# A change to a kernel

A Trainium2 kernel in Tile. Each change is traced through the code before it is run; then its result is given, and at the end why.

## The inputs

From the reference program:

~~~python
D_MODEL = 1024
BATCH = 1
SEQ = 256
DEPTH = 1
MIX_WIDTH = D_MODEL
HEAD_DIM = 64
SWA_Q_HEADS = 8
SWA_KV_HEADS = 2
SWA_GROUP = SWA_Q_HEADS // SWA_KV_HEADS
WINDOW = 128
BLOCK = 128
DIFF_HEADS = 4
DIFF_VDIM = 2 * HEAD_DIM
Q_BLOCK = 128
SWA_Q_COLS = SWA_Q_HEADS * HEAD_DIM
SWA_KV_COLS = SWA_KV_HEADS * HEAD_DIM
DIFF_QK_COLS = DIFF_HEADS * 2 * HEAD_DIM
DIFF_V_COLS = DIFF_HEADS * DIFF_VDIM
IN_COLS = SWA_Q_COLS + 2 * SWA_KV_COLS + 2 * DIFF_QK_COLS + DIFF_V_COLS
SWA_OUT = SWA_Q_HEADS * HEAD_DIM
DIFF_OUT = DIFF_HEADS * DIFF_VDIM
MEM_LEN = 256
CROSS_HEADS = 4
CROSS_HEAD_DIM = D_MODEL // CROSS_HEADS
D_FF = 4 * D_MODEL
ROPE_THETA = 10000.0
NORM_EPS = 1e-5
DEPTH_2 = 2
D_FF_2 = 2816
N_EVEN = (DEPTH_2 + 1) // 2
N_ODD = DEPTH_2 // 2
N_ADA = 9
EPS = 1e-6
NEG_INF = -1e30
CONV_WIDTH = 512
CONV_GROUPS = 8
CONV_TAPS = 3
MLA_HEADS = 8
MLA_NOPE = 64
MLA_ROPE = 32
MLA_V = 64
Q_LORA = 256
KV_LORA = 128
HY_IN = 3 * CONV_WIDTH + Q_LORA + KV_LORA + MLA_ROPE
def setup_inputs(seed=0):
    out = dict(first_inputs(seed))
    for name, value in second_inputs(seed + 1).items():
        if name != "x":
            out[name + "_2"] = value
    return out
def setup_inputs(seed=0):
    import zlib
    import numpy as np
    out = dict(_drawn_inputs(seed))
    spreads = {}
    factors = {'g_mix': 3.006,
     'sinks': 7.919,
     'lambda_q1': 3.711,
     'lambda_k2': 8.0,
     'g_diff': 4.324,
     'g_cross': 8.0,
     'g_mem': 8.0,
     'g_mlp': 3.185,
     'g_final': 2.747,
     'norm_g_2': 5.022,
     'final_g_2': 8.43,
     'hy_q_norm_2': 60.353,
     'hy_kv_norm_2': 64.0,
     'nsa_cmp_pe_2': 57.976,
     'nsa_gate_b_2': 64.0,
     'nsa_cmp_w1_2': 3.115}
    for name, (base, spread) in spreads.items():
        noise = np.random.default_rng([zlib.crc32(name.encode()), seed]).standard_normal(out[name].shape)
        drawn = base * np.exp(spread * noise) if base else spread * noise
        out[name] = __import__('jax').numpy.asarray(drawn.astype(out[name].dtype))
    for name, factor in factors.items():
        out[name] = (out[name] * factor).astype(out[name].dtype)
    return out
~~~

## The kernel

This version passes the check below. Parts that the changes do not touch are left out, as marked.

~~~python
import math
from collections import deque
from contextlib import ExitStack
import numpy as np
import concourse.bass as bass
import concourse.tile as tile
from concourse import mybir
import concourse._compat as _compat
def _warn_once_fixed(msg, *args, **kwargs):
    pass
_compat.warn_once_per_call_stack = _warn_once_fixed
_compat.log.warn_once_per_call_stack = _warn_once_fixed
F = mybir.dt.float32
R = mybir.dt.float32r
# ... lines 15 to 17 left out
OP = mybir.AluOpType
AX = mybir.AxisListType
P = 128
S = 256
D = 1024
KD = D // P
# ... lines 24 to 29 left out
LEAD = 1
HY = 14
NS = 20
# ... lines 33 to 39 stand in the diff
WARM = 13
ADA_FROM = 24
ADA_TO = 90
def _tiles(w):
    K, M = w.shape
    return w.reshape(K // P, P, M // P, P).transpose(0, 2, 1, 3)
def _units(seq):
    T, _, n = seq.shape
    per = 2048 // n
    assert T % per == 0
    u = seq.reshape(T // per, per, P, n).transpose(0, 2, 1, 3)
    return np.ascontiguousarray(u).reshape(T // per, P, per * n)
def pack_pairs(w):
    t = _tiles(w)
    K, M = t.shape[:2]
# ... lines 55 to 77 left out
def layout(i):
# ... lines 79 to 96 left out
    cv = g("w_ckv")[0][:, D:]
# ... lines 98 to 150 left out
def constants():
# ... lines 152 to 164 left out
    kz = np.zeros((P, 32))
# ... lines 166 to 180 left out
    join = lambda xs: np.ascontiguousarray(np.concatenate([x.astype(np.float32) for x in xs], 1))
# ... lines 182 to 184 left out
        self.at, o = {}, 0
# ... lines 186 to 197 left out
        self.fn, self.unit, self.sub, self.raw, self.late, self.more = fn, unit, sub, raw, late, more
# ... lines 199 to 223 left out
class Kernel:
    def __init__(self, tc, ctx, dram, out):
        self.tc, self.nc, self.dram, self.out = tc, tc.nc, dram, out
        pool = lambda n, b, **k: ctx.enter_context(tc.tile_pool(name=n, bufs=b, **k))
        self.const = pool("const", 1)
        self.work = pool("work", 2)
        self.gp = pool("gp", GP)
        self.rawp = pool("rawp", RAW_BUFS)
# ... lines 232 to 240 stand in the diff
        return self.work.tile(shape or [P, S], dt, name=name, tag="t", bufs=9)
    def c(self, name, shape, dt=F):
        return self.const.tile(shape, dt, name=name, tag=name)
    def ps(self, name, shape, tag, bufs=2, dt=F):
        return self.psum.tile(shape, dt, name=name, tag=tag, bufs=bufs)
    def otile(self):
        return self.ps("o", [P, S], "O")
    def act(self, out, in_, func=AF.Copy, **k):
        if func in (AF.Exp, AF.Silu, AF.Sqrt, AF.Sin):
            self.now = func
        return self.nc.scalar.activation(out, in_, func, **k)
# ... lines 252 to 261 left out
    def scaled(self, n, out, in_, scale):
        if n:
# ... lines 264 to 281 stand in the diff
            if s.unit is not None and s.unit not in self.index:
                self.index[s.unit] = len(entries)
                entries.append([(nreg + LEAD, 0) if s.raw else (nreg, 1), s.unit, s.raw, []])
                nreg += not s.raw
            if s.sub is not None:
                e = self.index[s.unit]
                self.subs.append((e, len(entries[e][3])))
                entries[e][3].append(s.sub)
        self.order = sorted(range(len(entries)), key=lambda e: entries[e][0])
        self.entries = entries
        self.live, self.raws, self.next_dma = 0, {}, 0
# ... lines 293 to 300 left out
            t = self.rawp.tile([P, 2048], F, name="raw", tag="raw")
# ... lines 302 to 309 left out
    def pump(self, must, ahead=SPLIT_AHEAD):
        while self.next_split <= must + ahead and self.next_split < len(self.subs):
# ... lines 312 to 317 left out
            hi = self.hp.tile([P, 1024], R, name="whi", tag="whi")
            lo = self.hp.tile([P, 1024], R, name="wlo", tag="wlo")
# ... lines 320 to 338 left out
    def run(self, steps):
        self.stream_init(steps)
        s_i = -1
        for s in steps:
# ... lines 343 to 350 left out
            elif s.sub is not None:
# ... lines 352 to 357 left out
                s.fn(*self.parts.pop(s_i))
                if s.lazy:
                    self.pump(s_i, SPLIT_AHEAD + 1 - s.lazy)
            else:
# ... lines 362 to 368 stand in the diff
        def done(pr, ps, behind=True):
            if st is not None and "rbs" not in st:
                st.setdefault("wait", []).append(lambda: done(pr, ps))
            elif pr == head - 1 and behind:
                st["behind"] = lambda: done(pr, ps, False)
            elif pr < head:
                t = [self.g("un") for _ in range(2)]
                b = [self.w("unb", [P, 1], bufs=4) for _ in range(2)]
                for m in range(2):
                    self.nc.vector.tensor_reduce(b[m], ps[m][:, S:S + 2], AX.X, OP.add)
                    self.nc.vector.tensor_tensor(t[m], ps[m][:, :S], st["rbs"], OP.mult)
                    if not biased:
                        self.act(t[m], t[m], AF.Identity, bias=b[m])
                if biased:
                    biased(pr, t, b)
                else:
                    evac(pr, Two(*t))
            else:
                evac(pr, ps)
        for s0 in range(0, total, sub_tiles):
            def fn(hi, lo, s0=s0):
                for t in range(s0, min(s0 + sub_tiles, total)):
                    pr, r = divmod(t, 2 * kc)
# ... lines 392 to 411 stand in the diff
            steps.append(Step(fn, (name, unit0 + u), (o, o + min(sub_tiles, total - s0) * P)))
        return steps
    def singles(self, name, x, kc, evac, early=False):
        steps, state = [], {}
        order = early_order(kc, KD) if early else [(m, k) for m in range(KD) for k in range(kc)]
        for s0 in range(0, KD * kc, 8):
            def fn(hi, lo, s0=s0):
                for t in range(s0, s0 + 8):
                    m, k = order[t]
                    if k == 0:
                        if early and m < KD // 2:
                            if m % 2 == 0:
# ... lines 424 to 434 stand in the diff
            steps.append(Step(fn, (name, u), (o, o + 1024)))
        for n, s in enumerate(steps[-2:]):
            s.lazy, s.quiet = n + 1, True
        return steps
    def rowsteps(self, name, x, width, evac, unit0=0, nk=8, kk=4, sub_k=2, tags=("mm", "mm")):
        steps, state = [], {}
        for k0 in range(0, nk, sub_k):
            def fn(hi, lo, k0=k0):
                if k0 == 0:
                    state["ps"] = [self.ps("mm", [P, 512], t) for t in tags]
                last = k0 + sub_k == nk
                ks = range(k0, k0 + sub_k)
# ... lines 447 to 454 stand in the diff
            steps.append(Step(fn, (name, unit0 + u), (r * width, (r + sub_k) * width)))
        return steps
    def norm_part(self, st, c, n, xc, gain, dst=None):
# ... lines 458 to 464 stand in the diff
            if i == n - 1 or "first" in st:
                self.flush()
        if c in st.get("keep", ()):
            st["xg", c] = self.g("xg")
            nc.gpsimd.tensor_scalar(st["xg", c], xc, gain(c), None, op0=OP.mult)
        gains = st.get("two")
        for key in ("", "2") if gains else ("",):
            sq = self.t("sq")
            if key:
                self.act(sq, xc, AF.Square, scale=gains(c))
            elif st.get("first") and c % 2:
                nc.vector.tensor_mul(sq, xc, xc)
            else:
                self.act(sq, xc, AF.Square)
            if i == n - 1:
                st["last" + key] = sq
            elif i == 0:
# ... lines 482 to 490 left out
    def norm_sum(self, st, width, eps, tag="O", table=None):
        nc = self.nc
        two = "two" in st
        ps = self.ps("ssum", [P, 4], tag)
# ... lines 495 to 521 left out
    def along(self, out, by):
        for tb in range(2):
            self.mm(out[:, tb * P:tb * P + P], by[:, tb:tb + 1].to_broadcast([P, P]), self.eye)
    def norm_bc(self, st, scale=1.0):
        rb = self.ps("rb", [P, S], "S")
        self.along(rb, st["by"])
        st["rbs"] = self.g("rbs") if st.get("own") else self.w("rbs", [P, S], bufs=1)
        self.act(st["rbs"], rb, scale=scale)
        for f in st.pop("wait", ()):
            f()
    def norm_apply(self, st, gain, shift, c0, c1):
        nc = self.nc
        last = None
        for c in range(c0, c1):
            t = self.t("nt")
            if ("xg", c) in st:
# ... lines 538 to 544 stand in the diff
                nc.vector.scalar_tensor_tensor(*last, op0=OP.add, op1=OP.subtract)
# ... lines 546 to 552 stand in the diff
        quiet = lambda xs: [setattr(x, "quiet", True) for x in xs]
        n1 = Step(lambda: self.norm_sum(st, width, eps, table=table))
        n2 = Step(lambda: self.norm_bc(st))
# ... lines 556 to 564 left out
        at = 2 if head == 2 else 3
        st["shift"] = shift
        if "two" not in st and head == 2:
            st["keep"] = range(KD)
        def times_gain():
            for c in range(KD):
                st["xg", c] = self.g("xg")
                self.nc.gpsimd.tensor_scalar(st["xg", c], self.x[:, c, :], gain(c), None, op0=OP.mult)
        out = gs[:1] + [n1] + ([Step(times_gain)] if head == 3 else []) + gs[1:at] + [n2] + gs[at:e - 1]
        out += [ap[0]] + gs[e - 1:e] + [ap[1], Step(behind)] + list(after) + gs[e:]
        quiet(gs[:e + 2])
        return out
# ... lines 577 to 589 stand in the diff
        steps = []
        M = self.M[l]
        def piece(s, q, n):
            kk, b = divmod(n, 2)
            k = 2 * q + kk
            def fn(raw):
                if k == 0 and b == 0:
                    st["acc", s] = self.w("adacc", [P, D], bufs=2)
                half = st["acc", s][:, b * 512:(b + 1) * 512]
                src = raw[:, n * 512:(n + 1) * 512]
                scale = self.sc[:, k:k + 1]
                if k == 0:
                    self.act(half, src, scale=scale)
                elif k in ADA_DVE:
                    nc.vector.scalar_tensor_tensor(half, src, scale, half, op0=OP.mult, op1=OP.add)
                else:
                    self.act(src, src, scale=scale)
                    nc.gpsimd.tensor_tensor(half, half, src, OP.add)
# ... lines 608 to 614 stand in the diff
                        self.mm(ps[32 * g:32 * g + 32, :], self.Z, st["acc", s][:, jh * 512:(jh + 1) * 512])
                n = P if r < 4 else 64
# ... lines 617 to 620 left out
        def post(r):
            def fn():
# ... lines 623 to 629 stand in the diff
                    if s > 8:
                        continue
                    for jh in range(2):
                        g = (2 * s + jh) % 4
                        nc.vector.tensor_add(M[:, s, 4 * jh:4 * jh + 4], tp[:, :, 32 * g],
                                             self.ada_b[:, l, s, 4 * jh:4 * jh + 4])
                    if s in (1, 4, 7):
                        nc.vector.scalar_tensor_tensor(M[:, s, :], M[:, s, :], 1.0, self.norm_g[:, l, s // 3, :],
                                                       op0=OP.add, op1=OP.mult)
                    elif s in (2, 8):
                        nc.vector.tensor_scalar(M[:, s, :], M[:, s, :], 0.5, None, op0=OP.mult)
            return fn
        for s in range(9):
            for q in range(4):
                steps.append([piece(s, q, n) for n in range(4)])
# ... lines 645 to 648 left out
    def with_ada(self, steps):
        units = self.ada_steps(0) + self.ada_steps(1)
        loud = [n for n, s in enumerate(steps) if s.sub is not None and not s.quiet]
        lo, hi = ADA_FROM, len(loud) - ADA_TO
# ... lines 653 to 664 left out
    def scores(self, q, kz, tag="S", mask="caus"):
        ps = self.ps("sc", [P, 3, P], tag)
        if mask == "caus":
            self.mm(ps[:, 0:3:2, :], self.identb, self.mask[:, 0:3:2, :], start=True, stop=False)
        else:
            self.mm(ps, self.identb, self.mask, start=True, stop=False)
        self.mm(ps[:, 0, :], q[:, :P], kz[:, :P], start=False, stop=True)
        self.mm(ps[:, 1:3, :], q[:, P:], kz, start=False, stop=True)
        return ps
    def softmax(self, ps, sink=None, factor=None, roomy=False):
        nc = self.nc
        nm = self.w("nm", [P, 2], bufs=4)
        ps0, ps1 = ps[:, 0, :], ps[:, 1:3, :].rearrange("p a b -> p (a b)")
        nc.vector.tensor_reduce(nm[:, 0:1], ps0, AX.X, OP.max, negate=True)
        nc.vector.tensor_reduce(nm[:, 1:2], ps1, AX.X, OP.max, negate=True)
# ... lines 680 to 686 stand in the diff
        sm = self.w("sm", [P, 2], bufs=4)
        self.act(p[0], ps0, AF.Exp, bias=nm[:, 0:1], accum_out=sm[:, 0:1])
        self.act(p[1], ps1, AF.Exp, bias=nm[:, 1:2], accum_out=sm[:, 1:2])
        se = None
        if sink is not None:
            se = self.w("se", [P, 2], bufs=4)
            self.act(se, nm, AF.Exp, bias=self.sinks[:, sink:sink + 1])
        return p, sm, se, factor
    def inv_sum(self, sm, se, factor):
        nc = self.nc
        if se is not None:
            nc.vector.tensor_add(sm, sm, se)
        r = self.w("r", [P, 2], bufs=4)
        nc.vector.reciprocal(r, sm)
        if factor is not None:
# ... lines 702 to 710 left out
        ps = self.ps("pT", [P, 3, P], "T")
# ... lines 712 to 719 left out
    def rope(self, ps, C, Sn, perm, scale=None, tag="S"):
        raw = self.g("ra")
        self.act(raw, ps)
        def fin(outs):
            nc = self.nc
            rot = self.ps("rot", [P, S], tag)
            self.mm(rot, perm, raw)
            t1 = self.t("rt1")
            t2 = self.t("rt2")
            for t, a, b in ((t1, raw, C), (t2, rot, Sn)):
                if scale is None:
# ... lines 731 to 733 left out
            for rows, dst in outs:
                nc.vector.tensor_add(dst, t1[rows], t2[rows])
        return fin
    def tables_times(self, n, rbs, scale=None):
        out = [self.g("tab") for _ in range(2)]
        for t, a in zip(out, self.tab[n]):
            if scale is None:
                self.nc.vector.tensor_tensor(t, a, rbs, OP.mult)
            else:
# ... lines 743 to 755 stand in the diff
        self.nc.gpsimd.memset(t[z], 0.0)
        return t
    def load_consts(self):
# ... lines 759 to 761 left out
        self.x = self.c("x", [P, KD, S])
# ... lines 763 to 767 left out
        for c in range(2, KD, 2):
# ... lines 769 to 793 left out
    def late_loads(self):
        nc = self.nc
        rowp = self.c("rowp", [P, ROWP.size])
        self.posi = [self.g("posi", I32) for _ in range(2)]
        nc.sync.dma_start(self.posi[0], self.dram["pos"][:, 0, :])
# ... lines 799 to 802 left out
        for n, e in ((0, 384), (384, 640), (640, 896)):
            t = self.w("mtmp", [P, 384], tag="p", bufs=4)
# ... lines 805 to 811 stand in the diff
    def late_consts(self):
        nc = self.nc
# ... lines 814 to 876 left out
    def first_block(self):
        nc = self.nc
        steps = [Step(self.load_consts)]
        st = {}
        xs = lambda c: self.x[:, c, :]
        gcol = lambda n: (lambda c: self.col(n)[:, c:c + 1])
        st["first"] = True
        st0 = st
        def first_part():
            for c in range(KD):
                self.norm_part(st0, c, KD, xs(c), gcol("g_mix"), self.h_dst0)
# ... lines 888 to 890 left out
        self.h_dst0 = self.h_dst()
        steps.append(Step(first_part))
# ... lines 893 to 905 stand in the diff
            if pr == 0:
                pend["tab"] = self.tables_times(0, st0["rbs"])
                pend[0, 0] = self.rope(ps[:, 0, :], *pend["tab"], self.perm64)
                vt = self.t("vat")
                nc.vector.tensor_tensor(vt, ps[:, 1, :], st0["rbs"], OP.mult)
                pend["v"] = vt
            else:
                for m in range(2):
                    pend[pr, m] = self.rope(ps[:, m, :], *pend["tab"], self.perm64, 0.125 if pr < 5 else None)
        def fin_in(pr):
# ... lines 916 to 922 stand in the diff
                    for tb in range(2):
                        nc.tensor.transpose(tp[:, tb, :], vt[:, tb * P:tb * P + P], self.eye)
                    va[0] = self.g("va")
                    self.copy(va[0], tp.rearrange("p a b -> p (a b)"))
                    return
                for m in range(2):
                    if pr < 3:
                        t = qr[2 * (pr - 1) + m] = self.g("qr")
                        outs = [(al, t)]
                    elif pr < 5:
                        t = qd[2 * (pr - 3) + m] = self.g("qd")
                        outs = [(al, t)]
                    else:
                        hd = 2 * (pr - 5) + m
                        for n in range(2):
                            kd[hd, n] = self.zeroed("kd", n)
# ... lines 939 to 951 left out
        for pr in range(2, 7):
# ... lines 953 to 996 left out
        def dN(hd):
            def fn():
# ... lines 999 to 1002 left out
                p1 = self.scale_p(*df.pop((hd, 1)))
# ... lines 1004 to 1011 left out
        def dP(hd):
            def fn():
# ... lines 1014 to 1022 left out
                od = dall["o"][hd]
# ... lines 1024 to 1032 left out
        def dM():
            s = dall["s"]
            nc.vector.reciprocal(s, dall["r"])
            for hd in range(4):
                od = dall["o"][hd]
# ... lines 1038 to 1040 left out
        def dO(hd):
            def fn():
                tp = self.ps("odT", [P, 2, P], "T")
                od = dall["o"][hd]
# ... lines 1045 to 1054 left out
        ck, cv = {}, {}
        def evac_ck(pr, ps):
            for m in range(2):
                ck[2 * pr + m] = self.g("ck")
                nc.vector.tensor_tensor(ck[2 * pr + m], ps[:, m, :], stm["rbs"], OP.mult)
        def evac_cv(half):
            def fn(tb, ps):
                for n in range(2):
                    t = cv[tb, 2 * half + n] = self.g("cv")
                    self.scaled(n, t, ps[:, n * S:(n + 1) * S], stm["rr"][:, tb:tb + 1])
            return fn
        def residual(st, gate, gain, plain=False):
# ... lines 1067 to 1076 stand in the diff
        steps += merge(rest + self.pairs("w_ck", hms, KD, evac_ck, npairs=4), att)
        csteps = []
# ... lines 1079 to 1085 stand in the diff
        def evac_cq(pr, ps):
            for m in range(2):
                t = cq[2 * pr + m] = self.g("cq")
                nc.vector.scalar_tensor_tensor(t, ps[:, m, :], 1.0 / 16, stc["rbs"], op0=OP.mult, op1=OP.mult)
        cqs = self.pairs("w_cq", h, KD, evac_cq, npairs=4, st=stc)
        xa = {}
        def xS(hd, tb):
            def fn():
                ps = self.ps("sc", [P, S], "S")
                for n in range(2):
                    self.mm(ps, cq[2 * hd + n][:, tb * P:tb * P + P], ck[2 * hd + n], start=n == 0, stop=n == 1)
                nm = self.w("nm", [P, 2], bufs=4)
                nc.vector.tensor_reduce(nm[:, 0:1], ps, AX.X, OP.max, negate=True)
                p = self.w("p", [P, 3 * P], bufs=4)
                sm = self.w("sm", [P, 2], bufs=4)
# ... lines 1101 to 1106 left out
        def xT(hd):
            def fn():
                tp = self.ps("pT", [P, 2, S], "T")
# ... lines 1110 to 1137 left out
        stu = {}
        outs = self.singles("w_co", osrc, KD, residual(stu, None, gcol("g_mlp")), True)
        steps += xatt[2:-2] + merge(outs[:2], xatt[-2:]) + outs[2:]
# ... lines 1141 to 1155 stand in the diff
            st["two"] = gcol("g_final")
            g2 = self.c("g2", [P, KD])
            nc.vector.tensor_mul(g2, self.col("g_final"), M[:, 1, :])
            st["gain"] = lambda c: g2[:, c:c + 1]
        steps += self.normed(stu, mlp, eps=1e-5)
        steps.append(Step(two))
        steps += self.singles("w_down", gsrc, 32, residual(st, None, lambda c: st["gain"](c)))
        self.st = st
        def keep_x(c):
            def fn():
# ... lines 1166 to 1168 left out
                nc.vector.scalar_tensor_tensor(xs(c), xs(c), self.col("g_final")[:, c:c + 1], st["rb1"],
                                               op0=OP.mult, op1=OP.mult)
            return Step(fn, late=2 + c)
        self.keep_x = [keep_x(c) for c in range(KD)]
        return steps
    def ff(self, l, f):
        st, nc = self.st, self.nc
        M = self.M[l]
        s0 = 0 if f == 0 else 6
        first, last = (l, f) == (0, 0), (l, f) == (1, 1)
        gain = lambda c: st["gain"](c) if first else M[:, s0 + 1, c:c + 1]
        nxt = {(0, 0): lambda c: self.M[0][:, 4, c:c + 1], (0, 1): lambda c: self.M[1][:, 1, c:c + 1],
               (1, 0): lambda c: self.M[1][:, 4, c:c + 1],
# ... lines 1182 to 1200 stand in the diff
        steps += self.singles(f"w2_{l}{f}", self.gsrc, 22,
                              self.residual(self.st, lambda m: M[:, s0 + 2, m:m + 1], nxt, plain=last))
        return steps
    def hybrid(self):
        st, nc = self.st, self.nc
        M = self.M[0]
        xs = lambda c: self.x[:, c, :]
        h = self.h_src()
        z, y, cqn, ckvn = {}, {}, {}, {}
        stq, stk = {"own": True}, {"own": True}
        pend, q, kz, v = {}, {}, {}, {}
        def evac_z(pr, ps):
            for m in range(2):
# ... lines 1214 to 1220 left out
                elif i == 3:
                    pend["kr"] = self.rope(src, *self.tab[1], self.permM)
                else:
                    c, b = divmod(i - 4, 3)
                    if b == 0:
# ... lines 1226 to 1232 stand in the diff
                        a = self.t("ca")
                        cw = lambda j: self.col("conv")[:, 4 * j + c:4 * j + c + 1]
                        nc.vector.tensor_scalar(a, vp, cw(2), None, op0=OP.mult)
                        for j in (1, 2):
# ... lines 1237 to 1245 stand in the diff
            t = self.g("krr")
            pend.pop("kr")([(slice(0, P), t)])
            for hd in range(8):
# ... lines 1249 to 1258 stand in the diff
        small = lambda: (self.norm_sum(stq, 256, 1e-6), self.norm_sum(stk, 128, 1e-6, "S", AF.Exp))
        def bc():
            self.norm_bc(stq, scale)
            self.norm_bc(stk)
            pend["tab"] = self.tables_times(1, stq["rbs"])
# ... lines 1264 to 1267 left out
        def evac_q(pr, ps):
            if pr == 0:
                q.update({hd: self.g("q") for hd in range(8)})
            for m in range(2):
                if pr == 0:
                    pend[m] = self.rope(ps[:, m, :], *pend["tab"], self.permM, tag="SO"[m])
                else:
                    for e in range(2):
                        rows = slice(64 * e, 64 * e + 64)
                        nc.vector.tensor_tensor(q[4 * pr - 4 + 2 * m + e][0:64], ps[rows, m, :], stq["rbs"][rows],
                                                OP.mult)
        def fin_q(m):
            return Step(lambda: pend.pop(m)([(slice(32 * j, 32 * j + 32), q[4 * m + j][64:96]) for j in range(4)]),
                        late=0.9)
        def evac_k(pr, ps):
            for m in range(2):
# ... lines 1284 to 1297 stand in the diff
        ukv.append(Step(fn_v, ("hy_ukv", 0), (512, 1024)))
        uq = self.pairs("hy_uq", qsrc, 2, evac_q, npairs=3, tags=("mm", "T"))
        steps += uq[:1] + [fin_q(0), fin_q(1)] + zr[:1] + uq[1:] + zr[1:2] + ukv
        at, sw = [], {}
        def mS(hd):
            def fn():
                ps = self.scores(q[hd][0:96], kz[hd][0:96])
# ... lines 1305 to 1314 left out
        def mP(hd):
            def fn():
# ... lines 1317 to 1320 left out
                self.pv(sw["o"][64 * e:64 * e + 64, :], vv(0), vv(1), sw.pop(hd))
                if e == 1:
# ... lines 1323 to 1329 stand in the diff
        steps += merge(at[:-HY], zr[2:]) + merge(at[-HY:], outs[:2]) + outs[2:]
        return steps
    def nsa(self):
        st, nc = self.st, self.nc
        M = self.M[1]
        xs = lambda c: self.x[:, c, :]
        h = self.h_src()
        kb, kz, q, vt, o = {}, {}, {}, {}, {}
        cmp = {}
        def evac_in(pr, ps):
            if pr == 0:
                for m in range(2):
                    t = kb[m] = [self.g("kb"), self.g("kb")]
# ... lines 1343 to 1358 left out
        gate = {}
# ... lines 1360 to 1404 left out
            ps = self.ps("kc", [P, 32], "S")
# ... lines 1406 to 1453 left out
        def cT(half):
            def fn():
                s = cmp.pop(("p", half))
                tp = self.ps("cT", [P, 2, P], "T")
# ... lines 1458 to 1477 left out
        def nP(j, g, b):
            def fn():
# ... lines 1480 to 1483 left out
                if g == 1 and b == 1:
                    self.mm(sw["o"], cmp["v"][j % 4 // 2][:, j % 2, :], cmp["pT", j // 4], start=False)
# ... lines 1486 to 1490 left out
        def first(n):
# ... lines 1492 to 1494 left out
            for r, f in zip(NCMP[n // 16], (cS, cN, cT)):
                if n % 16 == r:
                    out.append(f(n // 16))
            return out
        att = rounds(32, first, lambda n: [nN(*items[n])], lambda n: [nT(*items[n])], lambda n: [nP(*items[n])],
                     lags=NLAGS)
# ... lines 1501 to 1507 stand in the diff
        steps += att[:-NS] + merge(att[-NS:], outs[:2]) + outs[2:]
        return steps
    def finish(self):
        st, nc = self.st, self.nc
        st["keep"] = range(3)
        gain = lambda c: self.col("final_g")[:, c:c + 1]
        def fn():
            rb = self.ps("rb", [P, S], "S")
            self.along(rb, st["by"])
            rbs = self.g("rbs")
            self.act(rbs, rb)
            for c in (4, 6, 0, 2):
                for n in (c, c + 1):
                    if ("xg", n) in st:
                        nc.gpsimd.tensor_tensor(self.x[:, n, :], st["xg", n], rbs, OP.mult)
# ... lines 1523 to 1534 left out
    out, held = [], []
# ... lines 1536 to 1543 left out
        held = [h for h in held if h[0] > 0]
# ... lines 1545 to 1570 left out
~~~

## The check

Each version is built for the chip and then run in the instruction-level simulator with its race detector on. The run must end, and the outputs must be finite and agree with the reference within bounds. A version can fail by a data race, a semaphore race, a deadlock, NaN or inf, wrong values, a read of memory that it has not written, or a refusal by the build. The simulator fills memory that was never written with NaN and refuses most reads of bytes that still belong to an earlier tile. Tile gives a tile its slot at its first write; tiles of one tag take their slots in the order in which the code first writes them, while other ready work may be reordered; a deadlock over slots is found when the kernel is built.

## Change 1, to the kernel above

~~~diff
--- before.py
+++ after.py
@@ -33,7 +33,9 @@
 ADA_DVE = ()
 ADA_LAGS = (0, 0, 1, 1, 3, 4)
 ADA_GAP = 2
-GP = 64
+GP = 32
+PAIRED = {"un", "posi", "mem", "kz", "ra", "tab", "qr", "qd", "kd", "vd", "ck", "cv", "cq", "xpT", "od", "q", "k", "v",
+          "kb", "xg", "vcz", "p0", "cu"}
 NFILL = (0, 1, 4, 5, 10, 13)
 NCMP = (2, 3, 5), (1, 3, 5)
 NLAGS = (0, 1, 4, 6)
@@ -232,9 +234,25 @@
         self.hp = pool("hp", SPLIT_BUFS)
         self.psum = pool("psum", 2, space=bass.MemoryType.PSUM)
         self.flip, self.now = 0, None
+        self.half = {}
         self.deferred, self.behind = [], None
     def g(self, name, dt=F, shape=None):
-        return self.gp.tile(shape or [P, S], dt, name=name, tag="g")
+        key = (name if name in PAIRED else "", dt)
+        t = self.half.pop(key, None)
+        n = 1
+        if t is None:
+            n = 0
+            t = self.half[key] = self.gp.tile([P, 2, S], dt, name=name, tag="g")
+        ap = t[:, n, :]
+        if shape:
+            names = " ".join(f"d{i}" for i in range(len(shape) - 1))
+            ap = ap.rearrange(f"p ({names}) -> p {names}", **{f"d{i}": x for i, x in enumerate(shape[1:])})
+        return ap
+    def two(self, name):
+        if name == "gg":
+            self.half.clear()
+        t = self.gp.tile([P, 2, S], R, name=name, tag="g")
+        return t[:, 0, :], t[:, 1, :], t.rearrange("p a b -> p (a b)")
     def w(self, name, shape, dt=F, tag=None, bufs=2):
         return self.work.tile(shape, dt, name=name, tag=tag or name, bufs=bufs)
     def t(self, name, shape=None, dt=F):
@@ -264,18 +282,30 @@
             self.nc.vector.tensor_scalar(out, in_, scale, None, op0=OP.mult)
         else:
             self.act(out, in_, scale=scale)
+    def summed(self, ps):
+        t = self.t("ft")
+        self.act(t, ps[:, 0, :])
+        self.nc.vector.tensor_add(t, ps[:, 1, :], t)
+        return t
     def split(self, hi, lo, src):
         self.act(hi, src)
         self.nc.vector.tensor_tensor(lo, src, hi.bitcast(F), OP.subtract)
     def mm(self, out, lhsT, rhs, start=True, stop=True):
         self.nc.tensor.matmul(out, lhsT, rhs, start=start, stop=stop, skip_group_check=True)
-    def mm3(self, out, w, x, start, stop, swap=False):
+    def mm3(self, out, w, x, start, stop):
         (wh, wl), (xh, xl) = w, x
-        prod = [(wh, xh), (wh, xl), (wl, xh)]
-        if swap:
-            prod = [(xh, wh), (xh, wl), (xl, wh)]
-        for n, (l, r) in enumerate(prod):
+        for n, (l, r) in enumerate([(xh, wh), (xh, wl), (xl, wh)]):
             self.mm(out, l, r, start=start and n == 0, stop=stop and n == 2)
+    def mm3w(self, out, w, x, start, stop):
+        (wh, wl), (xh, xl) = w, x
+        for n, (l, r) in enumerate([(wh, xh), (wh, xl), (wl, xh)]):
+            self.mm(out, l, r, start=start and n == 0, stop=stop and n == 2)
+    def mm2(self, out, w, x, start, stop):
+        (wh, wl), (xh, _, both) = w, x[:3]
+        self.mm(out.rearrange("p a b -> p (a b)"), wh, both, start=start, stop=False)
+        self.mm(out[:, self.hi_at(x), :], wl, xh, start=False, stop=stop)
+    def hi_at(self, x):
+        return 1 if len(x) > 3 else 0
     def stream_init(self, steps):
         entries, nreg, self.index, self.subs = [], 0, {}, []
         for s in steps:
@@ -362,7 +392,7 @@
                 s.fn()
         assert self.next_dma == len(self.entries) and not self.raws
     def pairs(self, name, x, kc, evac, unit0=0, npairs=None, st=None, head=0, tags=("mm", "mm"),
-              biased=None):
+              biased=None, wide=False):
         steps, state = [], {}
         sub_tiles = 8
         total = npairs * kc * 2
@@ -392,20 +422,24 @@
                     k, m = divmod(r, 2)
                     o = (t - s0) * P
                     w = (hi[:, o:o + P], lo[:, o:o + P])
-                    xh, xl = x[0](k), x[1](k)
-                    fl = dict(start=k == 0, stop=k == kc - 1)
+                    xh, xl = x(k)[:2]
                     if pr < head:
                         if r == 0:
                             state["ps"] = [self.ps("mm", [P, 512], "mm"), self.ps("mmt", [P, 512], "T")]
                         o = state["ps"][m]
-                        xs = self.h[0][:, k, :]
+                        xs = self.h[:, k, S:]
                         self.mm(o[:, :S + 2], w[0], xs, start=k == 0, stop=False)
                         self.mm(o[:, :S], w[0], xl, start=False, stop=False)
                         self.mm(o[:, :S + 2], w[1], xs, start=False, stop=k == kc - 1)
                     else:
-                        if r == 0:
+                        if r == 0 and wide:
+                            state["ps"] = [self.ps("mm", [P, 2, S], "mm"), self.ps("mm", [P, 2, S], "T")]
+                        elif r == 0:
                             state["ps"] = self.ps("mm", [P, 2, S], tags[pr % 2])
-                        self.mm3(state["ps"][:, m, :], w, (xh, xl), start=r == 0, stop=k == kc - 1)
+                        if wide:
+                            self.mm2(state["ps"][m], w, x(k), start=k == 0, stop=k == kc - 1)
+                        else:
+                            self.mm3w(state["ps"][:, m, :], w, (xh, xl), start=r == 0, stop=k == kc - 1)
                     if r == 2 * kc - 1:
                         done(pr, state["ps"])
             u, o = divmod(s0 * P, 2048)
@@ -424,11 +458,14 @@
                                 state["two"] = self.ps("mm", [P, 2, S], "mm")
                             state[m] = state["two"][:, m % 2, :]
                         else:
-                            state[m] = self.ps("mm", [P, S], "S" if early else "mm")
+                            state[m] = self.ps("mm", [P, S], "S") if early else self.ps("mm", [P, 2, S], "mm")
                     o = (t - s0) * P
                     first = k == 0 and not (early and m < KD // 2 and m % 2)
-                    self.mm3(state[m], (hi[:, o:o + P], lo[:, o:o + P]), (x[0](k), x[1](k)),
-                             start=first, stop=k == kc - 1)
+                    w = (hi[:, o:o + P], lo[:, o:o + P])
+                    if early:
+                        self.mm3w(state[m], w, x(k)[:2], start=first, stop=k == kc - 1)
+                    else:
+                        self.mm2(state[m], w, x(k), start=first, stop=k == kc - 1)
                     if k == kc - 1:
                         evac(m, state.pop(m))
             u, o = divmod(s0 * P, 2048)
@@ -447,8 +484,9 @@
                 for k, tb in [(k, tb) for tb in range(2) for k in ks] if last else [(k, tb) for k in ks for tb in range(2)]:
                     o = (k - k0) * width
                     t = slice(tb * P, tb * P + P)
+                    xh, xl = x(k)[:2]
                     self.mm3(state["ps"][tb][:, :width], (hi[:, o:o + width], lo[:, o:o + width]),
-                             (x[0](k)[:, t], x[1](k)[:, t]), start=k == 0, stop=k == nk - 1, swap=True)
+                             (xh[:, t], xl[:, t]), start=k == 0, stop=k == nk - 1)
                     if k == nk - 1:
                         evac(tb, state["ps"][tb])
             u, r = divmod(k0, kk)
@@ -458,7 +496,7 @@
         nc = self.nc
         i = st["i"] = st.get("i", -1) + 1
         if dst is not None:
-            hi, lo = dst(c)
+            hi, lo = dst(c)[:2]
             self.act(hi, xc, AF.Copy, scale=gain(c))
             self.deferred.append(lambda: nc.vector.scalar_tensor_tensor(
                 lo, xc, gain(c), hi.bitcast(F), op0=OP.mult, op1=OP.subtract))
@@ -538,7 +576,7 @@
                 nc.gpsimd.tensor_tensor(t, st.pop(("xg", c)), st["rbs"], OP.mult)
             else:
                 nc.vector.scalar_tensor_tensor(t, self.x[:, c, :], gain(c), st["rbs"], op0=OP.mult, op1=OP.mult)
-            hi, lo = self.h[0][:, c, :S], self.h[1][:, c, :]
+            hi, lo = self.h_part(c)[:2]
             sh = shift(c)
             self.act(hi, t, AF.Identity, bias=sh)
             if last:
@@ -546,7 +584,7 @@
             last = (lo, t, sh, hi.bitcast(F))
         nc.vector.scalar_tensor_tensor(*last, op0=OP.add, op1=OP.subtract)
     def shift_cols(self, sh):
-        hi, lo = self.h[0][:, :, S], self.h[0][:, :, S + 1]
+        hi, lo = self.h[:, :, 2 * S], self.h[:, :, 2 * S + 1]
         self.act(hi, sh)
         self.nc.vector.tensor_tensor(lo, sh, hi.bitcast(F), OP.subtract)
     def normed(self, st, gs, width=D, eps=1e-6, gain=None, shift=None, head=0, table=None, after=()):
@@ -577,13 +615,13 @@
     def h_dst(self):
         def dst(c):
             if c == 0:
-                hi = self.work.tile([P, KD, S + 2], R, name="hhi", tag="hhi", bufs=1)
-                lo = self.work.tile([P, KD, S], R, name="hlo", tag="hlo", bufs=1)
-                self.h = (hi, lo)
-            return self.h[0][:, c, :S], self.h[1][:, c, :]
+                self.h = self.work.tile([P, KD, 2 * S + 2], R, name="h", tag="h", bufs=1)
+            return self.h_part(c)
         return dst
+    def h_part(self, c):
+        return self.h[:, c, S:2 * S], self.h[:, c, :S], self.h[:, c, :2 * S], None
     def h_src(self):
-        return (lambda k: self.h[0][:, k, :S], lambda k: self.h[1][:, k, :])
+        return self.h_part
     def ada_steps(self, l):
         nc = self.nc
         st = {}
@@ -608,7 +646,7 @@
             return Step(fn, (f"ada{l}", 4 * s + q), raw=True, more=n < 3)
         def rows(r):
             def fn():
-                ps = self.ps("ada", [P, 512], "T")
+                ps = self.ps("ada", [P, 512], "O")
                 for s in (2 * r, 2 * r + 1):
                     for jh in range(2) if s < 9 else ():
                         g = (2 * s + jh) % 4
@@ -623,7 +661,7 @@
                 M.have.update((2 * r, 2 * r + 1))
                 n = P if r < 4 else 64
                 sb = st["sb"]
-                tp = self.ps("adat", [P, 4, P], "T")
+                tp = self.ps("adat", [P, 4, P], "O")
                 for c in range(4):
                     nc.tensor.transpose(tp[:, c, :n], sb[c // 2][:n, c % 2 * P:c % 2 * P + P], self.eye[:n, :n])
                 for s in (2 * r, 2 * r + 1):
@@ -680,7 +718,7 @@
         if sink is not None:
             nc.vector.tensor_scalar(nm, nm, self.nsinks[:, sink:sink + 1], None, op0=OP.min)
         if roomy:
-            p = self.g("p0")[:, :P], self.g("p1")
+            p = self.g("p0")[:, :P], self.g("p0")
         else:
             p = self.w("p", [P, 3 * P], bufs=4)
             p = p[:, :P], p[:, P:]
@@ -743,13 +781,14 @@
                 self.nc.vector.scalar_tensor_tensor(t, a, scale, rbs, op0=OP.mult, op1=OP.mult)
         return out
     def split_out(self, ps, name, scale=None):
-        hi, lo = self.g(name + "h", R), self.g(name + "l", R)
+        pair = self.two(name)
+        hi, lo = pair[:2]
         if scale is None:
             self.split(hi, lo, ps)
         else:
             self.act(hi, ps, AF.Copy, scale=scale)
             self.nc.vector.scalar_tensor_tensor(lo, ps, scale, hi.bitcast(F), op0=OP.mult, op1=OP.subtract)
-        return hi, lo
+        return pair
     def zeroed(self, name, keep):
         t = self.g(name)
         z = slice(64, 128) if keep == 0 else slice(0, 64)
@@ -805,7 +844,7 @@
             nc.sync.dma_start(t[:, :e - n], self.dram["cstb"][:, n:e])
             self.mtmp.append((t, n, e))
         nc.sync.dma_start(self.posi[1], self.dram["pos"][:, 1, :])
-        self.mem = [self.g(f"mem{c}") for c in range(KD)]
+        self.mem = [self.g("mem") for c in range(KD)]
         for c in range(KD):
             nc.sync.dma_start(self.mem[c], self.dram["memT"][:, c, :])
         self.issue()
@@ -893,13 +932,13 @@
         h = self.h_src()
         hm = {}
         def mdst(c):
-            hm[c] = (self.g(f"hmh{c}", R), self.g(f"hml{c}", R))
+            hm[c] = self.two("hm")
             return hm[c]
         stm = {"own": True}
         mparts = [Step(lambda c=c: self.norm_part(stm, c, KD, self.mem[c], gcol("g_mem"), mdst)) for c in range(KD)]
         msum = Step(lambda: self.norm_sum(stm, D, 1e-5, table=AF.Exp))
         mbc = Step(lambda: (self.norm_bc(stm), self.more_tables()))
-        hms = (lambda k: hm[k][0], lambda k: hm[k][1])
+        hms = lambda k: hm[k]
         qr, kz, va, qd, kd, vd = {}, {}, {}, {}, {}, {}
         pend = {}
         def evac_in(pr, ps):
@@ -916,7 +955,7 @@
             def fn():
                 al = slice(0, P)
                 if pr == 0:
-                    kz[0], kz[1] = self.zeroed("kz0", 0), self.zeroed("kz1", 1)
+                    kz[0], kz[1] = self.zeroed("kz", 0), self.zeroed("kz", 1)
                     pend.pop((0, 0))([(slice(0, 64), kz[0][0:64]), (slice(64, P), kz[1][64:P])])
                     tp = self.ps("vaT", [P, 2, P], "T")
                     vt = pend.pop("v")
@@ -1067,10 +1106,11 @@
             dst = None if plain else self.h_dst()
             def evac(m, ps):
                 xc = self.x[:, m, :]
-                if gate is None:
-                    nc.vector.tensor_add(xc, ps, xc)
-                else:
-                    nc.vector.scalar_tensor_tensor(xc, ps, gate(m), xc, op0=OP.mult, op1=OP.add)
+                for part in (ps,) if len(ps.shape) == 2 else (ps[:, 0, :], ps[:, 1, :]):
+                    if gate is None:
+                        nc.vector.tensor_add(xc, part, xc)
+                    else:
+                        nc.vector.scalar_tensor_tensor(xc, part, gate(m), xc, op0=OP.mult, op1=OP.add)
                 self.norm_part(st, m, KD, xc, gain, dst)
             return evac
         self.residual = residual
@@ -1079,7 +1119,7 @@
         for half in range(2):
             csteps += self.rowsteps("w_cv", hms, 512, evac_cv(half), unit0=2 * half)
         stc = {}
-        osrc = (lambda k: o[k][0], lambda k: o[k][1])
+        osrc = lambda k: o[k]
         outs = self.singles("w_out", osrc, KD, self.residual(stc, None, gcol("g_cross")), True)
         steps += merge(csteps[:6], datt) + csteps[6:7] + dend[:1] + csteps[7:] + dend[1:2] + merge(outs[:2], dend[2:]) + outs[2:]
         cq = {}
@@ -1141,15 +1181,14 @@
         gg = {}
         def evac_up(pr, ps):
             for m in range(2):
-                t = self.t("ft")
-                nc.vector.scalar_tensor_tensor(t, ps[:, m, :], 0.0, stu["rbs"], op0=OP.max, op1=OP.mult)
+                t = self.summed(ps[m])
+                nc.vector.scalar_tensor_tensor(t, t, 0.0, stu["rbs"], op0=OP.max, op1=OP.mult)
                 self.act(t, t, AF.Square)
-                gh, gl = self.g("gh", R), self.g("gl", R)
-                self.deferred.append(lambda gh=gh, gl=gl, t=t: self.split(gh, gl, t))
-                gg[2 * pr + m] = (gh, gl)
-        gsrc = (lambda k: gg[k][0], lambda k: gg[k][1])
+                g = gg[2 * pr + m] = self.two("gg")
+                self.deferred.append(lambda g=g, t=t: self.split(g[0], g[1], t))
+        gsrc = lambda k: gg[k]
         self.gg, self.gsrc = gg, gsrc
-        mlp = self.pairs("w_up", h, KD, evac_up, npairs=16, st=stu)
+        mlp = self.pairs("w_up", h, KD, evac_up, npairs=16, st=stu, wide=True)
         M = self.M[0]
         st = {}
         def two():
@@ -1182,19 +1221,19 @@
                (1, 1): lambda c: self.col("final_g")[:, c:c + 1]}[l, f]
         gg = self.gg
         def evac(pr, ps, b=None):
-            s = self.t("ft")
             if b:
+                s = self.t("ft")
                 self.act(s, ps[0], AF.Silu, bias=b[0])
                 nc.vector.scalar_tensor_tensor(s, ps[1], b[1], s, op0=OP.add, op1=OP.mult)
             else:
-                self.act(s, ps[:, 0, :], AF.Silu)
-                nc.vector.tensor_mul(s, ps[:, 1, :], s)
-            gh, gl = self.g("gh", R), self.g("gl", R)
-            self.deferred.append(lambda: self.split(gh, gl, s))
-            gg[pr] = (gh, gl)
+                s = self.summed(ps[0])
+                self.act(s, s, AF.Silu)
+                nc.vector.tensor_mul(s, self.summed(ps[1]), s)
+            g = gg[pr] = self.two("gg")
+            self.deferred.append(lambda: self.split(g[0], g[1], s))
         head = 3 if first else 2
         gs = self.pairs(f"w13_{l}{f}", self.h_src(), KD, evac, npairs=22, st=st, head=head,
-                        biased=evac)
+                        biased=evac, wide=True)
         steps = self.normed(st, gs, D, 1e-5 if first else 1e-6, gain, lambda: M[:, s0, :], head, AF.Silu,
                             self.keep_x if first else ())
         self.st = {}
@@ -1226,7 +1265,7 @@
                         t = z["u"] = self.g("cu")
                         self.act(t, src)
                     elif b == 1:
-                        t = z["v"] = self.g("cvv")
+                        t = z["v"] = self.g("cu")
                         nc.vector.tensor_mul(t, src, z["u"])
                     else:
                         vp = z["v"]
@@ -1237,9 +1276,8 @@
                             nc.vector.scalar_tensor_tensor(a[:, j:], vp[:, :S - j], cw(2 - j), a[:, j:],
                                                            op0=OP.mult, op1=OP.add)
                         nc.vector.tensor_mul(a, src, a)
-                        hi, lo = self.g("yh", R), self.g("yl", R)
-                        self.split(hi, lo, a)
-                        y[c] = (hi, lo)
+                        y[c] = self.two("y")
+                        self.split(y[c][0], y[c][1], a)
         scale = 96 ** -0.5
         zs = self.pairs("hy_in", h, KD, evac_z, npairs=8, st=st, head=2)
         def kr_fin():
@@ -1249,10 +1287,10 @@
                 kz[hd] = self.g("k")
                 nc.gpsimd.tensor_copy(kz[hd][64:96], t[64:96])
         def qdst(c):
-            cqn[c] = (self.g("cqh", R), self.g("cql", R))
+            cqn[c] = self.two("cqn")
             return cqn[c]
         def kdst(c):
-            ckvn[c] = (self.g("ckh", R), self.g("ckl", R))
+            ckvn[c] = self.two("ckvn")
             return ckvn[c]
         steps = self.normed(st, zs, D, 1e-6, lambda c: M[:, 4, c:c + 1], lambda: M[:, 3, :], 2)
         i6, i8, i10 = (steps.index(zs[n]) for n in (6, 8, 10))
@@ -1284,14 +1322,14 @@
                 for e in range(2):
                     rows = slice(64 * e, 64 * e + 64)
                     nc.vector.tensor_tensor(kz[4 * pr + 2 * m + e][0:64], ps[rows, m, :], stk["rbs"][rows], OP.mult)
-        qsrc = (lambda k: cqn[k][0], lambda k: cqn[k][1])
-        ksrc = (lambda k: ckvn[k][0], lambda k: ckvn[k][1])
+        qsrc = lambda k: cqn[k]
+        ksrc = lambda k: ckvn[k]
         ukv = self.pairs("hy_ukv", ksrc, 1, evac_k, npairs=2, tags=("mm", "T"))
         def fn_v(hi, lo):
             for tb in range(2):
                 ps = self.ps("mm", [P, 512], ("O", "mm")[tb])
                 t = slice(tb * P, tb * P + P)
-                self.mm3(ps, (hi[:, :512], lo[:, :512]), (ksrc[0](0)[:, t], ksrc[1](0)[:, t]), True, True, swap=True)
+                self.mm3(ps, (hi[:, :512], lo[:, :512]), (ckvn[0][0][:, t], ckvn[0][1][:, t]), True, True)
                 v[tb] = [self.g("v"), self.g("v")]
                 for n in range(2):
                     self.scaled(n, v[tb][n], ps[:, n * S:(n + 1) * S], stk["rr"][:, tb:tb + 1])
@@ -1323,7 +1361,7 @@
                     y[4 + hd // 2] = self.split_out(sw["o"], "o")
             return Step(fn)
         at = rounds(8, lambda n: [mS(n)], lambda n: [mN(n)], lambda n: [mT(n)], lambda n: [mP(n)])
-        ysrc = (lambda k: y[k][0], lambda k: y[k][1])
+        ysrc = lambda k: y[k]
         self.st = {}
         outs = self.singles("hy_out", ysrc, KD, self.residual(self.st, lambda m: M[:, 5, m:m + 1],
                                                               lambda c: M[:, 7, c:c + 1]), True)
@@ -1501,7 +1539,7 @@
         steps = self.normed(st, ins[:5], D, 1e-6, lambda c: M[:, 4, c:c + 1], lambda: M[:, 3, :], 2, AF.Silu)
         steps += ins[5:6] + vs[:2] + [cmp1(0)] + vs[2:3] + [cmp1(1)] + vs[3:] + [cmp2(0), cmp2(1)]
         steps += [Step(gates), Step(cmp3, late=1)]
-        osrc = (lambda k: o[k][0], lambda k: o[k][1])
+        osrc = lambda k: o[k]
         self.st = {}
         outs = self.singles("nsa_out", osrc, KD, self.residual(self.st, lambda m: M[:, 5, m:m + 1],
                                                                lambda c: M[:, 7, c:c + 1]), True)
~~~

### Trace

1. The hunks in order.
 - GP 64 to 32, and PAIRED added.
 - `g()` hands out halves of `[P,2,S]` tiles on tag g. `two()` hands out a whole tile.
 - `summed`, `mm3` (fixed orientation), `mm3w`, `mm2` and `hi_at` are added or changed.
 - `pairs`: `x(k)` replaces `x[0](k), x[1](k)`. With `wide`, it takes one mm bank and one T bank per pair.
 - `singles`: the non-early output becomes `[P,2,S]`. `rowsteps` uses the new `mm3`.
 - `norm_part`, `norm_apply`, `shift_cols`, `h_dst`: one tile `h` of 2S+2 columns per chunk.
 - ada `rows` and `post`: PSUM tag T to O.
 - `softmax`, `split_out`, mem, hm, kz: new pairings of names.
 - `residual` adds two parts. `evac_up`, ff `evac`, cu/y, cqn, ckvn, `fn_v` and the sources follow the new tuples.

2. Space. Before, gp held 64 x 1024 B = 65536 B; now it holds 32 x 2048 B = 65536 B. Before, h was 8 x 258 x 4 + 8 x 256 x 4 = 8256 + 8192 = 16448 B; now it is 8 x 514 x 4 = 16448 B. No growth, and no sum is owed.

3. Does `mm2` compute the three products? For h, `h_part` returns (columns 256:512, columns 0:256, columns 0:512, None). The moving operand is lo then hi, so `out[:,0,:]` gets wh*lo and `out[:,1,:]` gets wh*hi. `hi_at` sees length 4 and gives 1, so wl*hi lands in part 1. For `two()` the tuple has length 3, hi is the first half and `hi_at` is 0. Parts 0 and 1 sum to wh*hi + wh*lo + wl*hi in both layouts. The output is 512 fp32 = 2048 B, one bank, with N = 512, which the Trainium skill's PSUM page allows for one matmul.

4. Do the start flags clear a neighbour? That page says a first matmul clears the bits of the whole bank. In `wide`, m = 0 and m = 1 have separate tiles, hence separate banks, and each starts at k == 0. The wl product has `start=False` and follows a matmul that set all 512 columns. Non-early singles own a bank each: w_down runs k = 0..31, starting at 0 and stopping at 31. Early singles keep `first = k == 0 and not (... m % 2)`. The narrow pairs start only at r == 0 and go through `mm3w`, whose lhsT is w as before.

5. Head path. `xs = self.h[:, k, S:]` covers columns 256..513, which is 258 wide: hi plus the two shift columns. `shift_cols` writes columns 512 and 513. `o[:, :S]` gets xl = columns 0:256. The later reduction of `ps[m][:, S:S + 2]` still adds w*(shift hi + shift lo). Shapes and writers agree.

6. Who evacuates the second part? `summed` has ScalarE copy part 0 to t, then VectorE adds part 1 and t: one PSUM input and one SBUF input. `evac_up` then takes max 0 times rbs on the sum, not on the parts, so relu stays correct. ff applies Silu to the sum and multiplies by the second sum. `residual` iterates over one part for 2-D tiles and two for 3-D, so both the gated and the plain form add the whole product. Each VectorE instruction again has one PSUM input. Two engines read the bank in `summed`, but the data dependence on t orders the add after the copy.

7. PSUM slots of `wide`: tags mm, T, S and O with two buffers fill eight banks. For w_up, head 0, one pair takes 16 tiles, which is two steps. gs[0], n1, gs[1], n2, then gs[2]: pair 0 waits for rbs holding mm and T slot 0, and n2 drains pair 0 before pair 1 opens at gs[2]. n1 uses O and n2 uses S, so neither needs mm or T. For head 2, n2 comes before gs[2]. Pair 1 goes behind until the behind step, and pair 2 opens after it. For head 3, pairs 0 and 1 are open before n2 and pair 2 opens at gs[4] after it. No third buffer is demanded in any of the three.

8. Does ada on O need a third O slot? `rows` fills one O tile (its evacuation lies partly in left-out lines); `post` transposes into another and reads it in the same function. The printed `sw["o"]` accumulator in hybrid holds one O across the e = 0 and e = 1 steps, leaving one. Rope on "SO" opens and reads its tile within its own finish. The left-out attention of the first block decides whether two are ever held there; the printed lines do not show it.

9. gp slots at the tightest place. w_up has 16 pairs x 2 = 32 gg tiles, exactly 32 slots, and all live until w_down reads them. Before, it was 64 singles in 64 slots, so the load is equal. Could a stale half be handed out later and pin a slot? `two("gg")` runs `self.half.clear()`, so an older half cannot be picked up after gg starts. `stu` has no "own", so its rbs comes from `work`. Head is 0, so there is no keep and no un. In w_down, `st` has no keep at that time. `times_gain` comes after the w_down steps and takes four tiles as gg drains. The older tiles have only earlier accessors. It closes.

10. Other peaks. ff has 22 gg plus four xg pairs from keep, 26 in all. While heads run, the last gg have been read. Hybrid has y 8, q 4, k 4, v 2, cqn 2, ckvn 1, tab 1, cu, ra and the rbs pair, below 32. First block: hm 8, mem 4, qr 2, qd 2, kz 1, kd 4, vd about 2, then ck 4, cv 4 and o 8, staggered in time. Pairing delays a release only until its sibling dies, and the names are grouped by role. An odd name such as va or krr costs half a slot. The total at each moment cannot be formed, because the attention steps are left out. A slot shortage is possible there but not shown.

11. Pair halves and data. posi is keyed with I32, so it never joins F tiles. `two` makes R tiles written by `split` or by the act plus subtract, hi and lo both, before `both` is read. Is the deferred lo of gg issued before its reader? The deferral is the same call at the same place, and `hi` and `lo` are slices of one tile, so Tile orders the reader of `both` behind both writers. `cu` for z["v"] reads z["u"] from the other half, with no overlap. p0 uses `[:, :P]` of one half and the full other half.

12. Interfaces. `rowsteps` and `fn_v` formerly used swap=True, and the new `mm3` has that product list. `g(shape=...)` rearranges 256 columns, so a left-out caller with another product would be refused; none is printed. A left-out `x[0](k)` or `self.h[0]` cannot be judged.

13. Weighing. Arithmetic, bank flags, writers and sizes close. What remains is slot supply: gp coupling in the first block and O sharing with ada, either of which would appear as a build deadlock. The riskiest new access is the 32nd gg tile with 32 slots, closed by `self.half.clear()` and by the absence of any other live g tile. The forecast is a pass, with deadlock as the main alternative.

Verdict before the run: it passes the check (chance of passing: 75 in 100).

### Result

The version passed the check. It also gave the right result on a Trainium2 chip.

## Why change 1 passed

A near version deadlocked:

~~~text
DeadlockException: Deadlock detected!
Tile raw_4007 (needed by I-4008, InstDMACopy from kernel.py::331) is waiting for a slot of tag 'raw' (without tag= or offset=, a tile's tag is its name) of pool 'rawp' (bufs=4); all of that tag's slots are held by raw_3806, raw_3866, raw_3930, raw_3936.
[cut]
~~~

From that version to this one:

~~~diff
--- before.py
+++ after.py
@@ -250,4 +250,6 @@
         return ap
     def two(self, name):
+        if name == "gg":
+            self.half.clear()
         t = self.gp.tile([P, 2, S], R, name=name, tag="g")
         return t[:, 0, :], t[:, 1, :], t.rearrange("p a b -> p (a b)")
~~~

The rule comes from the code and from Tile's slot handling: a slot of tag g frees only when both halves of its `[P, 2, S]` tile are finished. `w_up` has 16 pairs and makes two "gg" tiles per pair. That is 32 tiles in `GP = 32` slots, all still held when `w_down` starts reading them. No slot is spare, so this is the tightest place.

`g()` keeps the unused second half of a tile in `self.half`. If that half is handed out after `w_up`, the old tile gains a late accessor and keeps its slot through all 32 gg tiles. The 32nd tile then waits for a slot whose release stands behind it in the program. In `two`, `if name == "gg": self.half.clear()` drops every open half first, so older tiles have only earlier accessors.

The near version lacked only these two lines, and Tile stopped while building. Its message names tag `raw` of pool `rawp`, with all four slots held; the printed part does not name tag g. Likely the stalled gg tiles blocked the matmuls and splits behind them, so the raw weight tiles were not released. Which open half did it is not printed. No program existed in that case, so nothing reached a chip; the passing version gave the right result on one.

The trace in hindsight. The forecast was right. Step 9 decided it: 32 gg tiles in 32 slots, with `self.half.clear()` preventing an older half from being handed out later. The near version deadlocks without that line. Steps 3 to 6 correctly recount the products, start flags, the 258-column head operand and the two-part sums.

Step 10 is false in "costs half a slot": an open half holds one whole slot of 2048 B per partition until both halves are finished, which is why one leftover can break 32 out of 32.

Steps 8, 10 and 12 left doubts on left-out lines: O tiles in the first block's attention, the first block's g total, and unseen callers. Step 7's "pair 2 opens after it" for head 2 also rested on the left-out value of `e`. The pass settles these for the build.

To carry over. When single tiles are paired into shared slots and one phase fills every slot, check that no half left open before that phase can be handed out after it, because that late use holds a whole slot throughout.
